# A change to a kernel

A Trainium2 kernel in Tile. Each change is traced through the code before it is run; then its result is given, and at the end why.

## The inputs

From the reference program:

~~~python
D_MODEL = 1024
BATCH = 1
SEQ = 256
DEPTH = 2
N_MIXERS = 2
N_POOL_LAYERS = (DEPTH + 1) // 2
N_MOBA_LAYERS = DEPTH // 2
POOL_WINDOWS = (2, 4, 8, 16)
N_POOL_GROUPS = len(POOL_WINDOWS)
POOL_GROUP = D_MODEL // N_POOL_GROUPS
HEAD_DIM = 64
N_HEADS = D_MODEL // HEAD_DIM
MOBA_BLOCK = 256
MOBA_TOPK = 3
Q_CHUNK = 128
NUM_BUCKETS = 32
MAX_DISTANCE = 1024
D_FF = 4 * D_MODEL
EPS = 1e-6
DEPTH_2 = 1
D_CONV = 1024
CONV_K = 31
D_RNN = 1280
LRU_HEADS = 16
LRU_BLOCK = D_RNN // LRU_HEADS
LRU_CONV_K = 4
LRU_C = 8.0
D_FF_2 = ((int(math.ceil(8 * D_MODEL / 3)) + 255) // 256) * 256
IN_SPLITS = (2 * D_CONV, D_RNN, D_RNN, D_MODEL, D_MODEL)
D_IN = sum(IN_SPLITS)
_drawn_inputs = setup_inputs
def setup_inputs(seed=0):
    out = dict(first_inputs(seed))
    for name, value in second_inputs(seed + 1).items():
        if name != "x":
            out[name + "_2"] = value
    return out
def setup_inputs(seed=0):
    import zlib
    import numpy as np
    out = dict(_drawn_inputs(seed))
    spreads = {}
    factors = {'norm_mix': 7.384,
     'norm_mlp': 3.835,
     'pool_scale': 3.608,
     'norm1_g_2': 4.959,
     'b_in_2': 3.388,
     'conv_dw_b_2': 12.495,
     'conv_ln_g_2': 142.965,
     'conv_ln_b_2': 132.477,
     'conv_b_out_2': 92.867,
     'lru_conv_b_2': 12.586,
     'lru_ba_2': 55.546,
     'lru_bx_2': 46.045,
     'norm2_g_2': 17.816,
     'norm_f_g_2': 23.239}
    for name, (base, spread) in spreads.items():
        noise = np.random.default_rng([zlib.crc32(name.encode()), seed]).standard_normal(out[name].shape)
        drawn = base * np.exp(spread * noise) if base else spread * noise
        out[name] = __import__('jax').numpy.asarray(drawn.astype(out[name].dtype))
    for name, factor in factors.items():
        out[name] = (out[name] * factor).astype(out[name].dtype)
    return out
~~~

## The kernel

This version passes the check below. Parts that the changes do not touch are left out, as marked.

~~~python
from contextlib import ExitStack
import numpy as np
import concourse.bass as bass
import concourse.tile as tile
from concourse import mybir
from concourse._compat import with_exitstack
F32 = mybir.dt.float32
F32R = mybir.dt.float32r
AF = mybir.ActivationFunctionType
ALU = mybir.AluOpType
AX = mybir.AxisListType
P = 128
S = 256
D = 1024
KD = 8
EPS = 1e-6
NH = 16
MASKED = -1e30
BUCKET_STARTS = [*range(16), 16, 21, 27, 35, 46, 59, 77, 99, 128, 166, 216]
RC = 10
DIAG = [(m, k) for b in (0, 5) for m in range(b, b + 5) for k in range(b, b + 5)
        if any(max(128 * m, 80 * h) < min(128 * m + 128, 80 * h + 80)
               and max(128 * k, 80 * h) < min(128 * k + 128, 80 * h + 80) for h in range(16))]
ND = len(DIAG)
SEAMS = [(slice(0, 32), slice(64, P)), (slice(0, 64), slice(96, P)), (slice(0, 32), slice(64, P)), (slice(0, 64), slice(96, P))]
VEC_PARTS = [
    ("b_mod0", 48), ("b_mod1", 48), ("norm_mix0", 8), ("norm_mix1", 8), ("norm_mlp0", 8), ("norm_mlp1", 8),
    ("pool_scale", 8), ("norm_final", 8), ("c", 8), ("norm1", 8), ("b_in", 52), ("conv_b", 8), ("ln_g", 8),
    ("ln_b", 8), ("conv_b_out", 8), ("lru_conv_b", 10), ("lru_conv_w", 40), ("lru_ba", 10), ("lru_bx", 10),
    ("lam", 10), ("norm2", 8), ("norm_f", 8), ("conv_w", 248),
]
VOFF = {}
_o = 0
for _n, _w in VEC_PARTS:
    VOFF[_n] = (_o, _w)
    _o += _w
NV = _o
NCST = 128 + 16 + 1
BG = (11, 15, 2, 10)
HP = 2000
EARLY_AT = (3, 4, 5, 5, 6, 7, 7, 8, 9, 9, 10, 11, 11, 12, 13, 13)
BIAS_AT = 8
OUT = (1, 2, 2, 3)
ND0 = 4
LOADS = "c0 c1 u0 c2 u1 c3 u2 s0 u3 s1 s2 s3"
PROG = "u0.0 u0.1 c2 r e u0.2 u1.0 u1.1 c3 u1.2 e u0.3 u1.3 s0 u2.0 e u2.1 u2.2 u2.3 s1 u3.0 e s2 u3.1 e u3.2 s3 u3.3 e"
SHARE0 = -1
WAIT = (8, 14)
SEQ = ("u4 u5 d0 d1 d2 d3 " + " ".join(f"u{u} d{u - 2}" for u in range(6, 16))).split()
RING = (0,)
NREL, NPOOL, RA, RB, N2, RF = 1, 4, 6, 14, 8, 2
SHARE = (1, 3, 1, 3, 3, 0)
class Stream:
    def __init__(self, tc, pools, raw_bufs, part_bufs, order_after):
        self.tc, self.nc, self.pools, self.order_after = tc, tc.nc, pools, order_after
        self.after, self.last, self.hold = (None, None), None, False
        self.order, self.raw, self.parts, self.at = [], {}, {}, {}
        self.raw_bufs, self.part_bufs = raw_bufs, part_bufs
        self.keep, self.kept, self.urgent = set(), {}, (8, 15)
        self.placed, self.ring = {}, 0
        self.loaded = self.split_next = 0
        self.pool_share = self.pool_next = 0
        self.halves = 0
    def add(self, key, src, kind="split", width=2048, placed=False):
        self.order.append((key, src, kind, width))
        if placed:
            self.placed[key] = None
    def _load(self):
        key, src, kind, width = self.order[self.loaded]
        if key in self.placed:
            t = self.placed[key](f"raw{self.loaded}")
        else:
            t = self.pools["raw"].tile([P, 2048], F32, tag="raw", name=f"raw{self.loaded}")
            self.at[key] = self.ring
            self.ring += 1
        self.nc.sync.dma_start(t[:, :width], src)
        self.raw[key] = t
        self.loaded += 1
    def _split(self):
        i = self.split_next
        self.split_next += 1
        key, src, kind, width = self.order[i]
        if kind != "split":
            return
        with self.tc.high_priority(HP if i in self.urgent else 0):
            self._split_unit(i, key)
    def _split_unit(self, i, key):
        raw = self.raw.pop(key)
        if key in self.keep:
            self.kept[key] = raw
        got = []
        for j in range(2):
            piece = raw[:, j * 1024:(j + 1) * 1024]
            hi = self.pools["hi"].tile([P, 1024], F32R, tag="hi", name=f"hi{i}_{j}")
            lo = self.pools["lo"].tile([P, 1024], F32R, tag="lo", name=f"lo{i}_{j}")
            i_hi = self.nc.scalar.copy(hi, piece)
            if i in self.urgent:
                self.last_urgent = (i_hi, i_hi)
            self.halves += 1
            e = self.nc.gpsimd if self.halves % 3 < self.pool_share or self.pool_next > 0 or (self.pool_share < 0 and j and i not in self.urgent) else self.nc.vector
            self.pool_next -= 1
            i_lo = e.tensor_sub(lo, piece, hi.bitcast(F32))
            for ins, other in zip((i_hi, i_lo), self.after):
                if other is not None and ins.ins.engine == other.ins.engine:
                    self.order_after(ins.ins, other.ins)
            self.last = (i_hi, i_lo)
            got.append((hi, lo))
        self.parts[key] = got
    def release(self, pool_next=0):
        if self.hold:
            self.hold = False
            self.pool_next = pool_next
            self.pump()
    def pump(self):
        more = True
        while more:
            more = False
            if self.loaded < len(self.order) and self._room(self.order[self.loaded][0]):
                self._load()
                more = True
            if not self.hold and self.split_next < self.loaded and (self.order[self.split_next][2] != "split"
                                                  or 2 * len(self.parts) + 2 <= self.part_bufs):
                self._split()
                more = True
    def _room(self, key):
        if key in self.placed:
            return self.placed[key] is not None
        held = [self.at[key] for have in (self.raw, self.kept) for key in have if key in self.at]
        return len(held) < self.raw_bufs
    def whole(self, key):
        return self.kept[key] if key in self.kept else self.raw[key]
    def drop(self, key):
        self.keep.discard(key)
        self.kept.pop(key, None)
        self.pump()
    def take(self, key):
        self.pump()
        if key in self.raw:
            return self.raw[key]
        got = self.parts[key]
        def block(j, n=1):
            hi, lo = got[j // 8]
            c = (j % 8) * P
            return hi[:, c:c + n * P], lo[:, c:c + n * P]
        return block
    def done(self, *keys):
        for key in keys:
            self.raw.pop(key, None)
            self.parts.pop(key, None)
        self.pump()
@with_exitstack
def blocks_kernel(ctx: ExitStack, tc: tile.TileContext, a: dict, out: bass.AP):
    nc = tc.nc
    V, A, T, G = nc.vector, nc.scalar, nc.tensor, nc.gpsimd
    NRAW, NPART = 5, 6
    const = ctx.enter_context(tc.tile_pool(name="const", bufs=1))
    raws = ctx.enter_context(tc.tile_pool(name="raws", bufs=NRAW))
    his = ctx.enter_context(tc.tile_pool(name="his", bufs=NPART))
    los = ctx.enter_context(tc.tile_pool(name="los", bufs=NPART))
    work = ctx.enter_context(tc.tile_pool(name="work", bufs=2))
    psum = ctx.enter_context(tc.tile_pool(name="psum", bufs=8, space=bass.MemoryType.PSUM))
    def bank(name):
        return psum.tile([P, 512], F32, tag="ps", name=name)
    vec = const.tile([P, NV], F32, name="vec")
    nc.sync.dma_start(vec, a["vec"])
    x = const.tile([P, KD, S], F32, name="x")
    nc.sync.dma_start(x, a["xT"])
    cst = const.tile([P, NCST], F32, name="cst")
    nc.sync.dma_start(cst, a["cst"])
    ident, pick = cst[:, :P], cst[:, P + 16:P + 17]
    ones = const.tile([P, P], F32, name="ones")
    V.memset(ones, 1.0)
    def col(name, j=0, n=1):
        o, w = VOFF[name]
        return vec[:, o + j:o + j + n]
    def order_after(ins, other):
        tc.add_manual_dep(ins, other.name, mybir.DependencyInfo(
            mybir.DependencyClass.NoSync, mybir.DependencyReason.DATA), reason="issue order")
    st = Stream(tc, {"raw": raws, "hi": his, "lo": los}, NRAW, NPART, order_after)
    background = []
    groups = [[], []]
    def grouped(ins):
        for other in groups[-2]:
            order_after(ins.ins, other.ins)
        groups[-1].append(ins)
    def next_group():
        groups.append([])
    def run_background(n):
        for _ in range(min(n, len(background))):
            background.pop(0)()
    last_mm, pinned = [None], [None]
    def pin(ins):
        if pinned[0] is not None:
            if pinned[0] is not True:
                order_after(ins.ins, pinned[0].ins)
            pinned[0] = ins
        return ins
    def in_place(ins):
        if last_mm[0] is not None:
            order_after(ins.ins, last_mm[0].ins)
    def mm3(ps, w, act, j, start, stop):
        wh, wl = w
        hi, lo = act
        pin(T.matmul(ps, wh, hi[:, j, :], start=start, stop=False, skip_group_check=True))
        pin(T.matmul(ps, wh, lo[:, j, :], start=False, stop=False, skip_group_check=True))
        last_mm[0] = pin(T.matmul(ps, wl, hi[:, j, :], start=False, stop=stop, skip_group_check=True))
    def unit_mm(key, ps, act, k_major=False, between=None, keep=False):
        block = st.take(key)
        order = [(m, k) for k in range(KD) for m in range(2)] if k_major else [(m, k) for m in range(2) for k in range(KD)]
        for n, (m, k) in enumerate(order):
            if between and n in between:
                between[n]()
            mm3(ps[:, m * S:(m + 1) * S], block(m * 8 + k), act, k, k == 0 and m == 0, k == 7)
        if not keep:
            st.done(key)
    def split_tiles(pool, n, name, tag="", bufs=1):
        hi = pool.tile([P, n, S], F32R, tag="act_hi" + tag, name=name + "_hi", bufs=bufs)
        lo = pool.tile([P, n, S], F32R, tag="act_lo" + tag, name=name + "_lo", bufs=bufs)
        return hi, lo
    class Outer:
        def __init__(self, keys, done, name):
            self.keys, self.done, self.i, self.name = keys, done, 0, name
            self.ps = None
        def start(self):
            if self.ps is None:
                self.ps = [bank(f"{self.name}{q}") for q in range(4)]
        def region(self, m):
            return self.ps[m % 4][:, (m // 4) * S:(m // 4 + 1) * S]
        def step(self, act, base):
            self.start()
            block = st.take(self.keys[self.i])
            for k in range(2):
                for m in range(8):
                    mm3(self.region(m), block(k * 8 + m), act, base + k, self.i == 0 and k == 0 and m < 4, False)
            st.done(self.keys[self.i])
            self.i += 1
        def last_two(self, acts, bases, between=None, hold=False):
# ... lines 238 to 241 left out
            for m in range(8):
                for q in range(2):
                    for k in range(2):
                        mm3(self.region(m), blocks[q](k * 8 + m), acts[q], bases[q] + k, False, q == 1 and k == 1)
                with tc.high_priority(HP), tc.issue_after(ahead[0].ins), tc.issue_after(ahead[1].ins):
                    self.done(m, self.region(m))
                if m == 1 and between:
                    between()
            st.done(*keys)
    class SumSq:
        def __init__(self, name):
            self.name, self.acc, self.count = name, None, 0
        def add(self, src, scale=1.0, behind=None):
            c = self.count
            self.count += 1
            with tc.high_priority(HP):
                sq = work.tile([P, S], F32, tag="sq", name=f"sq_{self.name}{c}", bufs=3)
                A.activation(sq, src, AF.Square, scale=scale)
                if c == 1:
                    self.acc = self.last
                elif c > 1:
                    acc = work.tile([P, S], F32, tag="sa", name=f"sa_{self.name}{c}")
                    ins = V.tensor_add(acc, self.acc, self.last)
                    if behind is not None:
                        order_after(ins.ins, behind.ins)
                    self.acc = acc
                self.last = sq
        def total(self, merged=True):
            with tc.high_priority(HP):
                self.ps = bank("ss_" + self.name)
                parts = [self.acc, self.last]
                if merged:
                    acc = work.tile([P, S], F32, tag="sa", name=f"sa_{self.name}8")
                    V.tensor_add(acc, self.acc, self.last)
                    parts = [acc]
                for s_ in parts:
                    for c in range(2):
                        in_place(pin(T.matmul(self.ps[:, c:c + 1], s_[:, c * P:(c + 1) * P], ones[:, :1],
                                              start=c == 0 and s_ is parts[0], stop=s_ is parts[-1],
                                              skip_group_check=True)))
        def inverse_root(self, eps=EPS):
            with tc.high_priority(HP):
                m = work.tile([P, 2], F32, tag="rs_m", name="rs_m" + self.name)
                V.tensor_scalar(m, self.ps[:, :2], 1.0 / D, eps, op0=ALU.mult, op1=ALU.add)
                w = work.tile([P, 2], F32, tag="rs_w", name="rs_w" + self.name)
                V.reciprocal(w, m)
                r = work.tile([P, 2], F32, tag="rs_r", name="rs_r" + self.name)
                root = A.activation(r, w, AF.Sqrt)
                st.after = (root, st.after[1])
            return r
    def spread(r, name, release=True):
        with tc.high_priority(HP):
            dg = work.tile([P, 2, P], F32, tag="dg", name="dg" + name)
            ps = bank("bc_" + name)
            for q in range(2):
                st.after = (st.after[0], V.tensor_scalar(dg[:, q, :], ident, r[:, q:q + 1], None, op0=ALU.mult))
                in_place(pin(T.matmul(ps[:, q * P:(q + 1) * P], ones, dg[:, q, :], start=q == 0, stop=True,
                                      skip_group_check=True)))
        if release:
            st.release()
        return ps[:, :S]
    SH1, SC1, G1, SH2, SC2, G2 = range(6)
    def add_mod(l, p, units=range(4)):
        for u in units:
            st.add(("mod", l, p, u), a["w_mod_rows"][l * 6 + p - 5, u], "mod")
    def add_quarter(q, *pieces):
        for p in pieces:
            st.add(("mod", 0, p, q), a["w_mod_cols"][p, q], "mod")
    def add_units(name, n, l=None):
        for u in range(n):
            st.add((name, u), a[name][u])
    st.keep = {("w_qk", 0), ("up1", 0), ("up1", 1)} | {("up0", u) for u in range(ND0)}
# ... lines 314 to 318 left out
    for load in LOADS.split():
        n = int(load[1:])
        if load[0] == "u":
            st.add(("up0", n), a["w_up"][0, n], placed=n not in RING)
        else:
            add_quarter(n, SC2 if load[0] == "c" else SH2)
    early = [(l, p, u) for l, p in ((0, G2), (1, SH1), (1, SC1), (1, SC2)) for u in range(4)]
    EARLY = {u: [] for u in range(18)}
# ... lines 327 to 367 left out
    ca = const.tile([P, KD, 32], F32, name="ca")
    csil = const.tile([P, KD], F32, name="csil")
    A.activation(csil, col("c", 0, 8), AF.Silu)
    V.tensor_copy(ca, csil.unsqueeze(2).broadcast_to((P, KD, 32)))
    modc = [const.tile([P, 48], F32, name=f"modc{l}") for l in range(2)]
    mod_ps, mod_acc = {}, {}
    rows = []
    def mod_quarter(p, q):
        w = st.take(("mod", 0, p, q))
        ps = bank(f"modq{p}{q}")
        for k in range(KD):
            g = slice(32 * (k % 4), 32 * (k % 4) + 32)
            pin(T.matmul(ps[g, :S], ca[:, k, :], w[:, k * S:(k + 1) * S], start=k < 4, stop=k >= 4,
                         skip_group_check=True))
        st.done(("mod", 0, p, q))
        with tc.high_priority(HP):
            row = rows[0].tile([P, S], F32, tag="mrow", name=f"modrow{p}{q}", bufs=2)
            A.copy(row, ps[:, :S])
        def end():
            with tc.high_priority(HP):
                pt = bank(f"modt{p}{q}")
                for h in range(2):
                    pin(T.matmul(pt[:, h:h + 1], row[:, h * P:(h + 1) * P], pick, start=h == 0, stop=True,
                                 skip_group_check=True))
                j = p * 8 + 2 * q
                V.tensor_tensor(modc[0][:, j:j + 2], pt[:, :2], col("b_mod0", j, 2), op=ALU.add)
        return end
    def mod_unit_v(pool, l, p, u):
        w = st.take(("mod", l, p, u))
        if u == 0:
            mod_acc[l, p] = pool.tile([P, 1024], F32, tag="kept", name=f"macc{l}{p}", bufs=2 if pool is mp0 else 1)
        acc = mod_acc[l, p]
        for k in range(2):
            c = csil[:, 2 * u + k:2 * u + k + 1]
            if u == 0 and k == 0:
                V.tensor_scalar(acc, w[:, :1024], c, None, op0=ALU.mult)
            else:
                V.scalar_tensor_tensor(acc, w[:, k * 1024:(k + 1) * 1024], c, acc, op0=ALU.mult, op1=ALU.add)
        st.done(("mod", l, p, u))
    def mod_sum_v(l, p):
        ps = mod_ps[l, p] = bank(f"mod{l}{p}")
        for q in range(4):
            T.matmul(ps[32 * q:32 * q + 32, :S], ones[:, :32], mod_acc[l, p][:, q * S:(q + 1) * S], start=True, stop=True,
                     skip_group_check=True)
    def mod_finish(l, p):
        row = work.tile([P, S], F32, tag="ht", name=f"modrow{l}{p}")
        V.tensor_copy(row, mod_ps[l, p][:, :S])
        pt = bank(f"modt{l}{p}")
        for h in range(2):
            T.transpose(pt[:, h * P:(h + 1) * P], row[:, h * P:(h + 1) * P], ident)
        V.tensor_tensor(
            modc[l][:, p * 8:(p + 1) * 8].rearrange("p (q h) -> p q h", h=2),
            pt[:, :S].rearrange("p (h q r) -> p q h r", h=2, q=4)[:, :, :, 0],
            col(f"b_mod{l}", p * 8, 8).rearrange("p (q h) -> p q h", h=2), op=ALU.add)
    def shift_bias(key, l, p, acc, ks=range(KD), first=True, last=True):
        w = st.whole(key).rearrange("p (m k c) -> p m k c", m=2, k=KD)
        for k in ks:
            if first and k == ks[0]:
                V.tensor_scalar(acc, w[:, :, k, :], mod_col(l, p, k), None, op0=ALU.mult)
            else:
                V.scalar_tensor_tensor(acc, w[:, :, k, :], mod_col(l, p, k), acc, op0=ALU.mult, op1=ALU.add)
        if last:
            st.drop(key)
    def shift_sum(acc, name):
        ps = bank("sb_" + name)
        for m in range(2):
            T.matmul(ps[:, m:m + 1], acc[:, m, :], ones[:, :1], start=m == 0, stop=True, skip_group_check=True)
        b = const.tile([P, 2], F32, name="sb_" + name)
        V.tensor_copy(b, ps[:, :2])
        return b
    def scale_split(dst, k, g):
        A.activation(dst[0][:, k, :], x[:, k, :], AF.Copy, scale=g[:, k:k + 1])
        return V.scalar_tensor_tensor(dst[1][:, k, :], x[:, k, :], g[:, k:k + 1], dst[0][:, k, :].bitcast(F32),
                                      op0=ALU.mult, op1=ALU.subtract)
    def lagged(m, ins, dst, g):
        for k in range(m - 1, m + (m == 7)):
            if k >= 0:
                order_after(scale_split(dst, k, g).ins, ins.ins)
    def scale_cols(name, l, p):
        g = const.tile([P, 8], F32, name=f"gs_{name}")
        V.scalar_tensor_tensor(g, modc[l][:, p * 8:(p + 1) * 8], 1.0, col(name, 0, 8), op0=ALU.add, op1=ALU.mult)
        return g
    def mod_col(l, p, j):
        return modc[l][:, p * 8 + j:p * 8 + j + 1]
    def scaled(dst, k, rs, g):
        with tc.high_priority(HP):
            V.scalar_tensor_tensor(dst, x[:, k, :], g[:, k:k + 1], rs, op0=ALU.mult, op1=ALU.mult)
    def shifted(act, k, t, l, p):
        with tc.high_priority(HP):
            A.activation(act[0][:, k, :], t, AF.Identity, bias=mod_col(l, p, k))
            V.scalar_tensor_tensor(act[1][:, k, :], t, mod_col(l, p, k), act[0][:, k, :].bitcast(F32), op0=ALU.add,
                                   op1=ALU.subtract)
    fb = ctx.enter_context(tc.tile_pool(name="fb", bufs=1))
    dram = ctx.enter_context(tc.tile_pool(name="scratch", bufs=1, space=bass.MemoryType.DRAM))
    pl = ExitStack()
    pp = pl.enter_context(tc.tile_pool(name="pp", bufs=1))
    rows.append(pp)
    ss = SumSq("a0")
    for k in range(KD):
        ss.add(x[:, k, :])
    ends = [mod_quarter(SH1, 0)]
    ss.total(False)
    ends.append(mod_quarter(SC1, 0))
    ends.pop(0)()
    rs0 = pp.tile([P, S], F32, name="rs0")
    V.tensor_copy(rs0, spread(ss.inverse_root(), "a0"))
    pooled = [pp.tile([P, KD, S], F32, name=f"pool_{n}") for n in ("x", "m")]
    def window_means(gi, wn):
        hp = pp.tile([P, 2, 16 + S], F32, tag="hp", name=f"hp{gi}", bufs=2)
        V.memset(hp[:, :, :16], 0.0)
        kk = slice(2 * gi, 2 * gi + 2)
        V.tensor_tensor(hp[:, :, 16:], x[:, kk, :], rs0.unsqueeze(1).broadcast_to((P, 2, S)), op=ALU.mult)
        A.copy(pooled[0][:, kk, :], hp[:, :, 16:])
        cur, lo_c, step = hp, 0, 1
        while step < wn:
            nx = pp.tile([P, 2, 16 + S], F32, tag="win", name=f"win{gi}_{step}", bufs=2)
            lo_c += step
            V.tensor_tensor(nx[:, :, lo_c:], cur[:, :, lo_c:], cur[:, :, lo_c - step:16 + S - step], op=ALU.add)
            cur, step = nx, 2 * step
        V.tensor_scalar(pooled[1][:, kk, :], cur[:, :, 16:], 1.0 / wn, None, op0=ALU.mult)
        for k in range(2):
            V.tensor_mul(pooled[1][:, 2 * gi + k, :wn], cur[:, k, 16:16 + wn], cst[:, P:P + wn])
    st.pool_share = SHARE0
    for gi, wn in enumerate((2, 4, 8, 16)):
        window_means(gi, wn)
    gq = const.tile([P, 3, 8], F32, name="gq")
    def quarter_factor(i, q, name, p):
        j = p * 8 + 2 * q
        V.scalar_tensor_tensor(gq[:, i, 2 * q:2 * q + 2], modc[0][:, j:j + 2], 1.0, col(name, 2 * q, 2), op0=ALU.add,
                               op1=ALU.mult)
    pool_hl = split_tiles(pp, 8, "pooled")
    def pool_inputs(q):
        quarter_factor(0, q, "norm_mix0", SC1)
        kk = slice(2 * q, 2 * q + 2)
        for k in (2 * q, 2 * q + 1):
            for t in pooled:
                i = A.activation(t[:, k, :], t[:, k, :], AF.Identity, scale=gq[:, 0, k:k + 1], bias=mod_col(0, SH1, k))
                if q == 3:
                    order_after(i.ins, st.last[0].ins)
        i = V.tensor_sub(pooled[1][:, kk, :], pooled[1][:, kk, :], pooled[0][:, kk, :])
        if q == 3:
            order_after(i.ins, st.last[1].ins)
        A.copy(pool_hl[0][:, kk, :], pooled[1][:, kk, :])
        V.tensor_sub(pool_hl[1][:, kk, :], pooled[1][:, kk, :], pool_hl[0][:, kk, :].bitcast(F32))
    for q in range(1, 4):
        for p in (SH1, SC1):
            ends.append(mod_quarter(p, q))
            ends.pop(0)()
            if p == SH1:
                pool_inputs(q - 1)
    ends.pop(0)()
    pool_inputs(3)
    ss = SumSq("b0")
    block = st.take(("w_pool", 0))
    ends.append(mod_quarter(G1, 0))
    for q in range(4):
        ps = bank(f"pool{q}")
        for m in range(2):
            for k in range(2):
                mm3(ps[:, m * S:(m + 1) * S], block(q * 4 + m * 2 + k), pool_hl, 2 * q + k, m == 0 and k == 0, k == 1)
        if q == 3:
            st.done(("w_pool", 0))
        ends.append(mod_quarter(G1, q + 1) if q < 3 else mod_quarter(SC2, 0))
        ends.pop(0)()
        j = G1 * 8 + 2 * q
        V.tensor_mul(gq[:, 1, 2 * q:2 * q + 2], modc[0][:, j:j + 2], col("pool_scale", 2 * q, 2))
        for m in range(2):
            k = 2 * q + m
            V.scalar_tensor_tensor(x[:, k, :], ps[:, m * S:(m + 1) * S], gq[:, 1, k:k + 1], x[:, k, :],
                                   op0=ALU.mult, op1=ALU.add)
            ss.add(x[:, k, :])
    pinned[0] = True
    ends.append(mod_quarter(SC2, 1))
    ends.pop(0)()
    ss.total(False)
    ends.pop(0)()
    for q in range(2):
        quarter_factor(2, q, "norm_mlp0", SC2)
    pl.close()
    bp = ExitStack()
    bpool = bp.enter_context(tc.tile_pool(name="bp", bufs=1))
    mps = ExitStack()
    mp0 = mps.enter_context(tc.tile_pool(name="mp0", bufs=2))
    spots = [n for n in range(ND0) if n not in RING]
    for i, n in enumerate(spots):
        where = (mp0, "kept") if i < 2 else (bpool, "bias")
        st.placed["up0", n] = lambda name, w=where: w[0].tile([P, 2048], F32, tag=w[1], name=name, bufs=2)
    st.pump()
    rows[0] = mp0
    part = split_tiles(fb, 8, "hs_mlp0", "A")
    act = split_tiles(fb, 8, "h_mlp0", "B")
    first_ps = {}
    sums = [(mp0 if u < ND0 - 2 else fb).tile([P, 2, P], F32, tag=("sums", "sacc")[u >= ND0 - 2], name=f"sums{u}",
                                              bufs=(ND0 - 2, 2)[u >= ND0 - 2]) for u in range(ND0)]
    known, through = [], set()
    def scale_known(q):
        if q > 1:
            quarter_factor(2, q, "norm_mlp0", SC2)
        for k in (2 * q, 2 * q + 1):
            with tc.high_priority(HP):
                scale_split(part, k, gq[:, 2, :])
    def shift_units():
        for u in sorted(first_ps):
            for q in known:
                if u < ND0 and (u, q) not in through:
                    shift_bias(("up0", u), 0, SH2, sums[u], (2 * q, 2 * q + 1), q == known[0], len(known) == 4 and q == known[-1])
                    through.add((u, q))
    def shift_known(q):
        known.append(q)
        shift_units()
        for k in (2 * q, 2 * q + 1):
            t = work.tile([P, S], F32, tag="ht", name=f"ht_mlp0{k}")
            scaled(t, k, root, gq[:, 2, :])
            shifted(act, k, t, 0, SH2)
    after_end = []
    for q in range(2):
        scale_known(q)
    root = const.tile([P, S], F32, name="root")
    def flush():
        while ends:
            ends.pop(0)()
            after_end.pop(0)()
    for token in PROG.split():
        if token == "e":
            flush()
            continue
        if token == "r":
            V.tensor_copy(root, spread(ss.inverse_root(), "b0"))
            continue
        kind, n, *q = token[0], *map(int, token[1:].split("."))
        if kind in "cs":
            ends.append(mod_quarter((SH2, SC2)[kind == "c"], n))
            after_end.append(lambda n=n, f=(shift_known, scale_known)[kind == "c"]: f(n))
            continue
        if n not in first_ps:
            first_ps[n] = bank(f"up0_{n}")
        block = st.take(("up0", n))
        for k in (2 * q[0], 2 * q[0] + 1):
            for m in range(2):
                mm3(first_ps[n][:, m * S:(m + 1) * S], block(m * 8 + k), part, k, k == 0 and m == 0, k == 7)
        if q[0] == 3:
            st.done(("up0", n))
        shift_units()
    def position_rows(mp):
        relx = mp.tile([33, NH], F32, tag="t512", name="relx")
        G.memset(relx, MASKED)
        G.dma_start(relx[:32, :], a["rel"])
        oneh = mp.tile([33, 384], F32, tag="t512", name="oneh")
        G.dma_start(oneh, a["oneh"])
        bps = bank("bias_rows")
        T.matmul(bps[:NH, :384], relx, oneh, start=True, stop=True)
        brow = mp.tile([NH, 384], F32, tag="q512", name="brow")
        V.tensor_copy(brow, bps[:NH, :384])
        d1 = dram.tile([NH, 384], F32, name="d1")
        G.dma_start(d1, brow)
        for h in range(2):
            t = bpool.tile([P, 8, 256], F32, tag="bias", name=f"bias{h}", bufs=2)
            G.dma_start(t, bass.AP(tensor=d1.tensor, offset=d1.offset + h * 8 * 384, ap=[[1, P], [384, 8], [1, 256]]))
            bias.append(t)
    bias = []
    def backwards(ap):
        return ap.rearrange("p (c s) -> p c s", c=2)[:, :, ::-1]
    def hidden_evac(mp, ps, name, root=None, b=None):
        t = mp.tile([P, 512], F32, tag="t512", name="relu" + name)
        if b is None:
            A.activation(t, ps, AF.Relu)
        else:
            for m in range(2):
                c = slice(m * S, (m + 1) * S)
                V.tensor_tensor(t[:, c], ps[:, c], root, op=ALU.mult)
                A.activation(t[:, c], t[:, c], AF.Relu, bias=b[:, m:m + 1])
        q = mp.tile([P, 512], F32, tag="q512", name="relusq" + name)
        V.tensor_mul(q, t, t)
        hi, lo = split_tiles(mp, 2, "hid" + name, bufs=3)
        A.activation(hi.rearrange("p a b -> p (a b)"), t, AF.Square)
        V.tensor_sub(lo.rearrange("p a b -> p (a b)"), q, hi.rearrange("p a b -> p (a b)").bitcast(F32))
        return hi, lo
    def mlp(l, mp, act, after, extras, hold, first=None):
        def done(m, ps):
            after(m, V.scalar_tensor_tensor(x[:, m, :], ps, mod_col(l, G2, m), x[:, m, :], op0=ALU.mult, op1=ALU.add))
        hid = {}
        down = Outer([(f"down{l}", u) for u in range(16)], done, f"down{l}")
        def waiting(n):
            for u in sorted(first_ps):
                if u <= n:
                    if u == 0:
                        flush()
                        shift_units()
                    hid[u] = hidden_evac(mp, first_ps.pop(u), f"0_{u}", root, shift_sum(sums[u], f"up0_{u}"))
        for token in SEQ if l == 0 else [t for u in range(16) for t in (f"u{u}", f"d{u - 2}")[:1 + (u >= 2)]]:
            u = int(token[1:])
            if token[0] == "d":
# ... lines 660 to 662 left out
                continue
            ps = bank(f"up{l}_{u}")
            if first and u < first[0]:
                unit_mm((f"up{l}", u), ps, first[1], u == 0, None if u else first[2])
# ... lines 667 to 681 left out
    sq0 = fb.tile([P, 2, P], F32, tag="sacc", name="sacc", bufs=2)
# ... lines 683 to 696 left out
    def after0(m, i):
        if m == 0:
            xg0.extend(split_tiles(fb, 8, "xg_mix1", "A"))
        ss.add(x[:, m, :], 1.0, i)
        lagged(m, i, xg0, gmix[0])
    mlp(0, mp0, act, after0, extras0, True)
    mps.close()
    at = ExitStack()
    ap = at.enter_context(tc.tile_pool(name="ap", bufs=1))
    ssa = ss
    act = split_tiles(fb, 8, "h_mix1", "B")
    def mix1_root():
        V.tensor_copy(root, spread(ssa.inverse_root(), "a1", False))
        for k in range(KD):
            if k == NREL:
                st.release(NPOOL)
            t = work.tile([P, S], F32, tag="ht", name=f"ht_mix1{k}")
            scaled(t, k, root, gmix[0])
            shifted(act, k, t, 1, SH1)
    qks = {}
    st.pool_share = 2
    ps = bank("qkp0")
    unit_mm(("w_qk", 0), ps, xg0, True, {RA: ssa.total, RB: mix1_root})
    b = shift_sum(sq0, "qk0")
    qk = qks[0] = ap.tile([P, 2, S], F32, tag="qk", name="qk0", bufs=2)
    z = ap.tile([P, S], F32, name="q0")
# ... lines 723 to 727 left out
    vt = ap.tile([P, 2, D], F32, name="vt")
    vps = [bank(f"v{q}") for q in range(4)]
    for u in range(4):
        block = st.take(("w_v", u))
# ... lines 732 to 749 left out
    def add_attn(m, ps):
        if m == 0:
            xg1.extend(split_tiles(fb, 8, "xg_mlp1", "B"))
        i = V.scalar_tensor_tensor(x[:, m, :], ps, mod_col(1, G1, m), x[:, m, :], op0=ALU.mult, op1=ALU.add)
        ss.add(x[:, m, :], 1.0, i)
        lagged(m, i, xg1, g)
# ... lines 756 to 758 left out
    def scores(u):
        qk = qks.pop(u)
        sp = [bank(f"s{u}_{h}") for h in range(2)]
        for q, cq in enumerate(cuts):
            for h in range(2):
                r = slice(64 * h, 64 * h + 64)
                T.matmul(sp[h][:, cq], qk[r, 0, q * P:(q + 1) * P], qk[r, 1, :P + q * P], start=q == 0, stop=True,
                         skip_group_check=True)
        for h in range(2):
            hd = 2 * u + h
            e = es[hd] = ap.tile([P, 384], F32, tag="e", name=f"e{hd}", bufs=4)
            mx = ap.tile([P, 8], F32, tag="mx", name=f"mx{hd}", bufs=4)
            for q, cq in enumerate(cuts):
                V.tensor_tensor(e[:, cq], sp[h][:, cq], bias[hd // 8][:, hd % 8, (1 - q) * P:], op=ALU.add)
                V.tensor_reduce(mx[:, q:q + 1], e[:, cq], axis=AX.X, op=ALU.max, negate=True)
            for q, cq in enumerate(cuts):
                last_exp[0] = A.activation(e[:, cq], e[:, cq], AF.Exp, bias=mx[:, q:q + 1],
# ... lines 776 to 779 left out
    def turn(u):
        for h in range(2):
            hd = 2 * u + h
            e = es.pop(hd)
            pt = bank(f"pt{hd}")
            for c in range(3):
                T.transpose(pt[:, c * P:(c + 1) * P], e[:, c * P:(c + 1) * P], ident)
            pTs[hd] = ap.tile([P, 384], F32, tag="pT", name=f"pT{hd}", bufs=3)
            A.copy(pTs[hd], pt[:, :384])
    def weigh(u):
        po = bank(f"po{u}")
        pT = [pTs.pop(2 * u + h) for h in range(2)]
        for c in range(2):
            for h in range(2):
                hd = 2 * u + h
                r = slice(64 * h, 64 * h + 64)
                T.matmul(po[r, c * P:S], vt[:, c, hd * 64:(hd + 1) * 64], pT[h][:, c * S:S + c * P], start=c == 0,
                         stop=c == 1, skip_group_check=True)
        o_hi, o_lo = (backwards(o[:, u, :]) for o in o_hl)
        po = po[:, :S].rearrange("p (c s) -> p c s", c=2)
        A.copy(o_hi, po)
        V.tensor_sub(o_lo, po, o_hi.bitcast(F32))
    for u in range(8):
        if u >= 1:
            ps = bank(f"qkp{u}")
            unit_mm(("w_qk", u), ps, act, False, {13: lambda: turn(u - 2)} if u >= 2 else None)
            qk = qks[u] = ap.tile([P, 2, S], F32, tag="qk", name=f"qk{u}", bufs=2)
            A.activation(backwards(qk[:, 0, :]), ps[:, :S].rearrange("p (c s) -> p c s", c=2), AF.Copy, scale=0.125)
            A.copy(qk[:, 1, :], ps[:, S:])
        if u >= 1:
# ... lines 810 to 818 left out
    sl = const.tile([P, 6, RC], F32, name="sl")
    lam = col("lam", 0, RC)
    order_after(V.tensor_scalar(sl[:, 0, :], lam, -1.0, None, op0=ALU.mult).ins, last_exp[1].ins)
    V.tensor_tensor(sl[:, 1, :], lam, sl[:, 0, :], op=ALU.min)
    order_after(A.activation(sl[:, 1, :], sl[:, 1, :], AF.Exp).ins, last_exp[0].ins)
    V.tensor_scalar(sl[:, 2, :], sl[:, 1, :], 2.0, None, op0=ALU.add)
    V.reciprocal(sl[:, 2, :], sl[:, 2, :])
# ... lines 826 to 844 left out
    sh = [fb.tile([P, 2, P], F32, tag="sacc", name=f"sacc{u}", bufs=2) for u in range(2)]
    for u in range(2):
        shift_bias(("up1", u), 1, SH2, sh[u])
    weigh(7)
    wo.last_two((o_hl, o_hl), (4, 6), None, True)
    at.close()
    bp.close()
    ssb = ss
    st.pool_share = 0
    act = split_tiles(fb, 8, "h_mlp1", "A")
    def mlp1_root():
        V.tensor_copy(root, spread(ssb.inverse_root(), "b1", False))
        for k in range(KD):
            if k == NREL:
                st.release(NPOOL)
            t = work.tile([P, S], F32, tag="ht", name=f"ht_mlp1{k}")
            scaled(t, k, root, g)
            shifted(act, k, t, 1, SH2)
    gn = const.tile([P, 8], F32, name="gn")
    V.tensor_mul(gn, col("norm_final", 0, 8), col("norm1", 0, 8))
    def extras1(mp, u):
        if 3 <= u < 7:
            mod_unit_v(mp, 1, G2, u - 3)
        if u == 7:
            mod_sum_v(1, G2)
        if u == 8:
            mod_finish(1, G2)
        if u == 1:
            root_weights()
    ss = SumSq("f1")
    wn = const.tile([P, 8], F32, name="wn")
    def root_weights():
        wt = work.tile([P, 8], F32, tag="wt", name="wt")
        wr = work.tile([P, 8], F32, tag="wt", name="wr")
        order_after(V.tensor_mul(wt, col("norm_final", 0, 8), col("norm_final", 0, 8)).ins, st.after[1].ins)
        V.tensor_scalar(wt, wt, EPS, None, op0=ALU.add)
        order_after(A.activation(wn, wt, AF.Sqrt).ins, st.after[0].ins)
        V.reciprocal(wr, wn)
        V.tensor_mul(wr, wr, wt)
        V.tensor_add(wn, wn, wr)
        V.tensor_scalar(wn, wn, 0.5, None, op0=ALU.mult)
    xg = []
    def after1(m, i):
        if m == 0:
            xg.extend(split_tiles(fb, 8, "xg", "B"))
        ss.add(x[:, m, :], wn[:, m:m + 1], i)
        lagged(m, i, xg, gn)
    with tc.tile_pool(name="mp1", bufs=2) as mp1:
        mlp(1, mp1, act, after1, extras1, False, (2, xg1, {RA: ssb.total, RB: mlp1_root}, sh, lambda: root))
    st.pool_share = SHARE[0]
    sbs = ExitStack()
    sb = sbs.enter_context(tc.tile_pool(name="sb", bufs=1))
    act_in = split_tiles(fb, 8, "h_in", "A")
    r1 = sb.tile([P, S], F32, name="r1")
    rr = sb.tile([P, S], F32, name="rr")
    rx_ps = []
    def in_root():
        V.tensor_copy(rr, spread(ss.inverse_root(EPS * EPS), "in"))
        for k in range(KD):
            t = work.tile([P, S], F32, tag="ht", name=f"ht_in{k}")
            scaled(t, k, rr, gn)
            A.copy(act_in[0][:, k, :], t)
            V.tensor_sub(act_in[1][:, k, :], t, act_in[0][:, k, :].bitcast(F32))
    for u in range(2):
        rx_ps.append(bank(f"rx{u}"))
        unit_mm(("w_rx", u), rx_ps[u], xg, u == 0, ({6: ss.total}, {RF: in_root})[u])
    def in_unit(key, name, k_major=False):
        ps = bank(name)
        unit_mm(key, ps, act_in, k_major)
        return ps.rearrange("p (m s) -> p m s", m=2)
    up = sb.tile([P, KD, 30 + S], F32, tag="tD", name="up")
    V.memset(up[:, :, :30], 0.0)
    cv = sb.tile([P, KD, S], F32, name="cv")
    xr = sb.tile([P, RC, 3 + S], F32, tag="tA", name="xr")
    V.memset(xr[:, :, :3], 0.0)
    xb = fb.tile([P, RC, S], F32, tag="act_hiB", name="xb", bufs=1)
    conv_ps = {}
    def conv_begin(j):
        conv_ps[j] = bank(f"conv{j}")
        A.activation(conv_ps[j][:, :S], up[:, j, :S], AF.Identity, scale=col("conv_w", j * 31), bias=col("conv_b", j))
    def conv_tap(j, k):
        ps = conv_ps[j][:, :S]
        V.scalar_tensor_tensor(cv[:, j, :] if k == 30 else ps, up[:, j, k:k + S], col("conv_w", j * 31 + k), ps,
                               op0=ALU.mult, op1=ALU.add)
    def residual(k):
        V.scalar_tensor_tensor(x[:, k, :], x[:, k, :], col("norm_final", k), r1, op0=ALU.mult, op1=ALU.mult)
    for u in range(5):
        if u < 2:
            z = sb.tile([P, 2, S], F32, tag=("tB", "tC")[u], name=f"rxz{u}")
# ... lines 934 to 937 left out
        for m in range(2):
            j = 2 * u + m
            A.activation(xr[:, j, 3:], z[:, m, :], AF.Identity, bias=col("b_in", 16 + j))
            A.activation(xb[:, j, :], xr[:, j, :S], AF.Identity, scale=col("lru_conv_w", j * 4), bias=col("lru_conv_b", j))
            for k in range(1, 4):
                V.scalar_tensor_tensor(xb[:, j, :], xr[:, j, k:k + S], col("lru_conv_w", j * 4 + k), xb[:, j, :],
                                       op0=ALU.mult, op1=ALU.add)
    ra = sb.tile([P, RC, S], F32, tag="tB", name="ra")
    ii = sb.tile([P, RC, S], F32, tag="tC", name="ii")
    def gates(which, half):
        dst, bias_name = ((ra, "lru_ba"), (ii, "lru_bx"))[which]
        w = st.take(("w_gate", 2 * which + half))
        ps = {}
        base = 5 * half
        def block(m, k, rows, cols, start, stop):
            c = (DIAG.index((m, k)) - half * (ND // 2)) * P
            T.matmul(ps[m][cols, :S], w[rows, c + cols.start:c + cols.stop], xb[rows, k, :], start=start, stop=stop,
                     skip_group_check=True)
        every = slice(0, P)
        for m in range(base, base + 5):
            ps[m] = bank(f"gate{which}_{m}")
            block(m, m, every, every, True, m == base + 4)
            if m > base:
                low, high = SEAMS[m - base - 1]
                block(m - 1, m, low, high, False, m - 1 == base)
                block(m, m - 1, high, low, False, False)
                grouped(A.activation(dst[:, m - 1, :], ps[m - 1][:, :S], AF.Sigmoid, bias=col(bias_name, m - 1)))
        m = base + 4
        grouped(A.activation(dst[:, m, :], ps[m][:, :S], AF.Sigmoid, bias=col(bias_name, m)))
        st.done(("w_gate", 2 * which + half))
    st.pool_share = SHARE[1]
    for u in range(8):
        z = in_unit(("w_glu", u), f"glu{u}")
        sg = work.tile([P, S], F32, tag="ht", name=f"sg{u}")
# ... lines 972 to 979 left out
    th = sb.tile([P, RC, S], F32, tag="tA", name="th")
    def pr(m):
        return slice(2 * m, 2 * m + 2)
    def lru_a(m):
        for j in (2 * m, 2 * m + 1):
            grouped(A.activation(th[:, j, :], ra[:, j, :], AF.Tanh, scale=sl[:, 4, j:j + 1]))
        V.tensor_mul(ii[:, pr(m), :], ii[:, pr(m), :], xb[:, pr(m), :])
    def lru_b(m):
        for j in (2 * m, 2 * m + 1):
            grouped(A.activation(ra[:, j, :], ra[:, j, :], AF.Exp, scale=sl[:, 5, j:j + 1]))
        A.activation(xb[:, pr(m), :], ra[:, pr(m), :], AF.Square)
        V.scalar_tensor_tensor(th[:, pr(m), :], xb[:, pr(m), :], 1.0, th[:, pr(m), :], op0=ALU.add, op1=ALU.mult)
    def lru_c(m):
        grouped(A.activation(th[:, pr(m), :], th[:, pr(m), :], AF.Sqrt))
        V.tensor_mul(ii[:, pr(m), :], ii[:, pr(m), :], th[:, pr(m), :])
        for j in (2 * m, 2 * m + 1):
            V.tensor_tensor_scan(xb[:, j, :], ra[:, j, :], ii[:, j, :], 0.0, op0=ALU.mult, op1=ALU.add)
    def lru_d(m):
        for j in (2 * m, 2 * m + 1):
            grouped(A.activation(rgl[:, j, :], rgl[:, j, :], AF.Gelu_apprx_tanh))
# ... lines 1000 to 1003 left out
    rgl = fb.tile([P, RC, S], F32, tag="act_loB", name="rgl", bufs=1)
    st.pool_share = SHARE[2]
# ... lines 1006 to 1009 left out
        for _ in range(5):
# ... lines 1011 to 1014 left out
    gg = [sb.tile([P, KD, S], F32, tag=t, name=f"gg{t}") for t in ("tA", "tG")]
    p_hl = [sb.tile([P, RC, S], F32R, tag=t, name=f"p_{n}") for n, t in (("hi", "tB"), ("lo", "tC"))]
    def prod(m):
        V.tensor_mul(xb[:, pr(m), :], xb[:, pr(m), :], rgl[:, pr(m), :])
        A.copy(p_hl[0][:, pr(m), :], xb[:, pr(m), :])
        V.tensor_sub(p_hl[1][:, pr(m), :], xb[:, pr(m), :], p_hl[0][:, pr(m), :].bitcast(F32))
    st.pool_share = SHARE[3]
# ... lines 1022 to 1028 left out
    st.pool_share = SHARE[4]
# ... lines 1030 to 1034 left out
    lru_out.step(p_hl, 2)
    lnps = bank("lnsum")
    for j in range(KD):
        T.matmul(lnps[:, :S], ones, cv[:, j, :], start=j == 0, stop=j == 7)
    mean = sb.tile([P, S], F32, name="mean")
    A.activation(mean, lnps[:, :S], AF.Copy, scale=1.0 / D)
    ss = SumSq("ln")
    for j in range(KD):
# ... lines 1043 to 1050 left out
    for j in range(KD):
        V.tensor_mul(cv[:, j, :], cv[:, j, :], rs)
        t = work.tile([P, S], F32, tag="ht", name=f"ut{j}")
        A.activation(t, cv[:, j, :], AF.Silu, scale=col("ln_g", j), bias=col("ln_b", j))
        A.copy(u_hl[0][:, j, :], t)
        V.tensor_sub(u_hl[1][:, j, :], t, u_hl[0][:, j, :].bitcast(F32))
    m_hl = [sb.tile([P, KD, S], F32R, tag=t, name=f"m_{n}") for n, t in (("hi", "tB"), ("lo", "tC"))]
    def mix_in(m, ps):
        t = work.tile([P, S], F32, tag="ht", name=f"mt{m}")
        V.scalar_tensor_tensor(t, ps, col("conv_b_out", m), gg[0][:, m, :], op0=ALU.add, op1=ALU.mult)
        V.tensor_add(t, t, gg[1][:, m, :])
        A.copy(m_hl[0][:, m, :], t)
        V.tensor_sub(m_hl[1][:, m, :], t, m_hl[0][:, m, :].bitcast(F32))
    st.pool_share = SHARE[5]
# ... lines 1065 to 1078 left out
    def add_mix(m, ps):
        i = V.tensor_add(x[:, m, :], x[:, m, :], ps)
        A.activation(act[0][:, m, :], x[:, m, :], AF.Copy, scale=col("norm2", m))
        V.scalar_tensor_tensor(act[1][:, m, :], x[:, m, :], col("norm2", m), act[0][:, m, :].bitcast(F32), op0=ALU.mult,
                               op1=ALU.subtract)
        ss.add(x[:, m, :], 1.0, i)
# ... lines 1085 to 1090 left out
    fp = ctx.enter_context(tc.tile_pool(name="fp", bufs=2))
    r2 = fp.tile([P, S], F32, name="r2", bufs=1)
    ss = SumSq("fin")
    xo = fp.tile([P, KD, S], F32, name="xo", bufs=1)
    def add_ffn(m, ps):
        i = V.tensor_add(x[:, m, :], x[:, m, :], ps)
        ss.add(x[:, m, :], 1.0, i)
        A.activation(xo[:, m, :], x[:, m, :], AF.Copy, scale=col("norm_f", m))
    def get_r2():
        V.tensor_copy(r2, spread(sn.inverse_root(), "n2"))
# ... lines 1101 to 1103 left out
    def ffn_evac(u, ps):
# ... lines 1105 to 1107 left out
        z = fp.tile([P, 2, S], F32, tag="fz", name=f"fz{u}")
        V.tensor_tensor(z, ps.rearrange("p (m s) -> p m s", m=2), r2.unsqueeze(1).broadcast_to((P, 2, S)), op=ALU.mult)
        s_ = fp.tile([P, S], F32, tag="fs", name=f"fs{u}")
        i = A.activation(s_, z[:, 0, :], AF.Silu)
        if u == 21:
            order_after(A.activation(wn[:, :1], wn[:, :1], AF.Sqrt).ins, i.ins)
        t = fp.tile([P, S], F32, tag="ft", name=f"ft{u}")
        V.tensor_mul(t, s_, z[:, 1, :])
        A.copy(cur[0][:, u % 2, :], t)
        V.tensor_sub(cur[1][:, u % 2, :], t, cur[0][:, u % 2, :].bitcast(F32))
    for u in range(23):
        if u < 22:
            ps = bank(f"ff{u}")
            unit_mm(("w_13", u), ps, act, u == 0, ({14: sn.total}, {N2: get_r2})[u] if u < 2 else None)
            pend.append((u, ps))
# ... lines 1123 to 1135 left out
def lay_out(inp):
    f = lambda n: np.asarray(inp[n], dtype=np.float32)
    def cols(v):
        return v.reshape(-1, P).T
    def mo(w):
        m = w.shape[1] // 256
        return w.reshape(8, P, m, 2, P).transpose(2, 1, 3, 0, 4).reshape(m, P, 2048)
    def pair(w, v):
        m = w.shape[1] // P
        return np.stack([w.reshape(8, P, m, P), v.reshape(8, P, m, P)]).transpose(3, 2, 0, 1, 4).reshape(m, P, 2048)
    def ko(w):
        return w.reshape(-1, 2, P, 1024).transpose(0, 2, 1, 3).reshape(-1, P, 2048)
# ... lines 1148 to 1166 left out
    for j in range(384):
        dist = 255 - j
        b = 32 if dist < 0 else max(i for i, s0 in enumerate(BUCKET_STARTS) if s0 <= dist)
        oneh[b, j] = 1.0
    gate = np.zeros((4, P, 13, P), np.float32)
# ... lines 1172 to 1199 left out
def kernel(**inputs):
# ... lines 1201 to 1205 left out
    for name, v in lay_out(inputs).items():
        v = np.ascontiguousarray(v)
        arrays[f"in_{name}_dram"] = v
        args[name] = nc.dram_tensor(f"in_{name}_dram", v.shape, mybir.dt.from_np(v.dtype), kind="ExternalInput").ap()
    out = nc.dram_tensor("out_0_dram", (P, KD, S), F32, kind="ExternalOutput").ap()
# ... lines 1211 to 1216 left out
~~~

## The check

Each version is built for the chip and then run in the instruction-level simulator with its race detector on. The run must end, and the outputs must be finite and agree with the reference within bounds. A version can fail by a data race, a semaphore race, a deadlock, NaN or inf, wrong values, a read of memory that it has not written, or a refusal by the build. The simulator fills memory that was never written with NaN and refuses most reads of bytes that still belong to an earlier tile. Tile gives a tile its slot at its first write; tiles of one tag take their slots in the order in which the code first writes them, while other ready work may be reordered; a deadlock over slots is found when the kernel is built. The race detector takes semaphore waits and drains, with what follows from them, as order. Queue order serves between TensorE's matmuls and transposes, except in the row-tile case below; on another engine it does not order a compute instruction's write after an earlier compute instruction's read, whatever the distance. It also counts as data races, when nothing orders them, two engines on one PSUM bank and 32-partition quadrant, reads included; two matmuls from different row tiles of one tiling mode into one bank and quadrant; and two Pool instructions in which different Q7 cores both read or both write the same 16 partitions, the cores being counted from each operand's start partition. A wait on an engine's compute instruction covers its earlier compute instructions. Most reads of SBUF or PSUM bytes last written under another tensor's name are refused, padding included.

## Change 1, to the kernel above

~~~diff
--- before.py
+++ after.py
@@ -43,7 +43,8 @@
 OUT = (1, 2, 2, 3)
 ND0 = 4
 LOADS = "c0 c1 u0 c2 u1 c3 u2 s0 u3 s1 s2 s3"
-PROG = "u0.0 u0.1 c2 r e u0.2 u1.0 u1.1 c3 u1.2 e u0.3 u1.3 s0 u2.0 e u2.1 u2.2 u2.3 s1 u3.0 e s2 u3.1 e u3.2 s3 u3.3 e"
+PROG = "c2 u0.0 e u0.1 u0.2 u1.0 c3 u1.1 e r u1.2 u0.3 s0 u1.3 e u2.0 u2.1 s1 u2.2 e s2 u2.3 e s3 u3.0 e u3.1 u3.2 u3.3"
+WARM = 0
 SHARE0 = -1
 WAIT = (8, 14)
 SEQ = ("u4 u5 d0 d1 d2 d3 " + " ".join(f"u{u} d{u - 2}" for u in range(6, 16))).split()
@@ -435,8 +436,10 @@
         b = const.tile([P, 2], F32, name="sb_" + name)
         V.tensor_copy(b, ps[:, :2])
         return b
-    def scale_split(dst, k, g):
-        A.activation(dst[0][:, k, :], x[:, k, :], AF.Copy, scale=g[:, k:k + 1])
+    def scale_split(dst, k, g, behind=None):
+        i = A.activation(dst[0][:, k, :], x[:, k, :], AF.Copy, scale=g[:, k:k + 1])
+        if behind is not None:
+            order_after(i.ins, behind.ins)
         return V.scalar_tensor_tensor(dst[1][:, k, :], x[:, k, :], g[:, k:k + 1], dst[0][:, k, :].bitcast(F32),
                                       op0=ALU.mult, op1=ALU.subtract)
     def lagged(m, ins, dst, g):
@@ -565,7 +568,7 @@
             quarter_factor(2, q, "norm_mlp0", SC2)
         for k in (2 * q, 2 * q + 1):
             with tc.high_priority(HP):
-                scale_split(part, k, gq[:, 2, :])
+                scale_split(part, k, gq[:, 2, :], st.last_urgent[0])
     def shift_units():
         for u in sorted(first_ps):
             for q in known:
@@ -587,6 +590,10 @@
         while ends:
             ends.pop(0)()
             after_end.pop(0)()
+    if WARM:
+        warm = bank("warm")
+        for _ in range(WARM):
+            pin(T.matmul(warm[:, :S], ident, x[:, 0, :], start=True, stop=True, skip_group_check=True))
     for token in PROG.split():
         if token == "e":
             flush()
~~~

### Trace

1. The diff, hunk by hunk.
 - `PROG` is reordered: `c2 u0.0 e ... s3 u3.0 e u3.1 u3.2 u3.3`. It drives the banks `up0_n`, `modq`, `modt` and `bc_b0`, the tiles `part`, `act`, `root` and `sums`, and the stream's `take`/`done` order. `WARM = 0` is new.
 - `scale_split` gains `behind=None` and, if it is given, an order edge on its ACT instruction.
 - `scale_known` passes `st.last_urgent[0]`.
 - An `if WARM:` block would take a bank `warm` and issue matmuls into it.

2. Is every token still present exactly once, in a legal accumulation order? u0 runs 0,1,2 and later 3; u1 runs 0, 1, 2, 3; u2 and u3 run 0 to 3 in order. c2, c3, s0 to s3 and r each occur once. `mm3` gets start `k == 0 and m == 0` and stop `k == 7`. Within a bank the start matmul comes first: k=0, m=0 clears the bits of the whole 2 KiB bank, and the m=1 columns then find clear bits and overwrite. The Trainium skill's PSUM page states that rule. u0 and u1 interleave, but `first_ps[n] = bank(f"up0_{n}")` gives each its own bank, so neither start clears the other's bits. This closes.

3. Does each `u n.q` read `part` columns that are already written? `scale_known(0)` and `scale_known(1)` run before PROG and fill k 0 to 3, which covers u0.0, u0.1, u1.0 and u1.1. c2 is ended by the first `e`, which comes after u0.0 and before u0.2; `after_end` then calls `scale_known(2)`, so k 4 and 5 exist for u0.2 and u1.2. c3 ends at the second `e`, and u1.2, u0.3 and u1.3 come after it. `quarter_factor(2, 2, ...)` runs inside `scale_known` after `end()` has written that quarter of `modc[0]`. No column is read before its writer.

4. `ends` and `after_end` are popped in pairs. Are they aligned? The code before PROG appends `mod_quarter(SC2, 1)`, pops c0's end, calls `ss.total`, and pops c1's end, so `ends` is empty at the start. Every c/s token appends one entry to each list. Each `e` then meets exactly one entry. At the end of PROG both lists are empty, so the later `flush()` in `waiting` has nothing to do.

5. `root` is now written later. `r` stands after c3's `e`; the first reader is `shift_known(0)`, at the `e` after `s0 u1.3`. `V.tensor_copy(root, ...)` is traced before it. `ss` is still the b0 object at that point, and `ss_b0` was filled by `ss.total(False)`. In `spread`, `in_place` and `pin` tie the matmuls to earlier traced matmuls only. Closed by the token order.

6. The shift sums. At `s0 ... e` known = [0] and `first_ps` holds 0 and 1. u2.0 is followed by `shift_units()`, which adds (2,0). s1's `e` adds q=1 for u0 to u2, and s2's adds q=2. `s3 u3.0`: after u3.0, `shift_units()` adds u3 for q = 0, 1, 2, first flag true at `known[0]`. The `e` makes known four long; q = 3 is done for u0 to u3 with last true, so `st.drop` runs for each. All 16 pairs are covered, with `through` preventing repeats. u3.1 comes after the drop of u3: does `take` still find it? The drop pops `kept` only; `parts` keeps u3 until `q[0] == 3` calls `st.done`. This closes.

7. Stream room. c2 is now taken before u0. With the placed callbacks set and `st.pump()` called, the loads go on as u0, c2, u1 (placed), c3, u2 (placed), s0, u3 (placed), s1. The ring holds u0, c2, c3, s0, s1 = 5, equal to `NRAW`. c2 done admits s2, c3 done admits s3, and s0 done admits the next. Each c/s is loaded before its take. Parts: u0, u1 and u2 make 2·3 = 6 halves = `NPART`; u3 is split when u0.3 calls `st.done`, long before u3.0. u2.0 starts after u0 and u1 are both done. Each reused raw, hi or lo slot belongs to a tile whose accessors are traced earlier.

8. Could the eight PSUM slots deadlock, since `ss_b0` now lives longer? Up to `r` the held banks are `ss_b0`, `up0_0` and `up0_1`, plus a `modq` or a `modt`, and `bc_b0` at `r`: at most 6 even if both mod banks overlap. After `r`, `ss_b0` and `bc_b0` are free, and the four `up0` banks plus `modq` and `modt` make 6. `modq` is released by `A.copy(row, ...)`, which is traced in the same call. Every wait for a slot therefore reaches earlier-traced work. At the end the four `up0` banks remain for `mlp`, whose lines are partly left out; that holding set is unchanged by the reorder.

9. The row tiles: `mrow` has bufs=2. Each `e` drains the one pending end before the next c/s, so at most one old row and one new row are live. `kept` takes u1 and u2 and `bias` takes u3; the later users of those tags come after the drops of step 6.

10. The new edge: is `st.last_urgent` set, and is its engine right? It is not initialised in `__init__`; `_split_unit` sets it when `i in self.urgent` = (8, 15). The lines with the first `st.add` calls are left out. The printed users are 8 SH1/SC1 quarters, then `w_pool`, four G1 quarters, c0, c1 and u0, which fits indices 8 = w_pool and 15 = u0. Both are split units, since `st.take(("w_pool", 0))` is called as a block. w_pool must be split before its use, so the attribute exists well before `scale_known(0)`.

11. Can that edge make a cycle? It runs from an ACT `activation` to an earlier-traced ACT `copy` of u0's second half, same engine, NoSync. That copy needs u0's DMA, a `hi` slot and `st.after` from a0; none of these needs `part`. The high priority of `scale_split` cannot lift it over the edge, and the data dependencies stay Tile's. `lagged` calls `scale_split(dst, k, g)` with the default, so nothing changes there.

12. `WARM` is 0, so the block adds no bank and no matmul. The new slots are all Tile-tracked, with no hand-written semaphore, and no new SBUF tile enters the space total.

13. Weighing: no fault was found on any traced path. The riskiest new access is u0.3 and u1.2 reading `part` columns that depend on c2 and c3; the two early `e` tokens close it, and `parts` keeping u3 closes the moved drop. What remains is the left-out `st.add` lines, which could upset step 10. The forecast is that the version passes.

Verdict before the run: it passes the check (chance of passing: 93 in 100).

### Result

The version passed the check.

## Why change 1 passed

A near version read memory that it had not written, or went out of bounds:

~~~text
RuntimeError: Attempt to read data for sbuf tensor root_637 (id: 127) accessed memory that's uninitialized
~~~

From that version to this one:

~~~diff
--- before.py
+++ after.py
@@ -44,5 +44,5 @@
 ND0 = 4
 LOADS = "c0 c1 u0 c2 u1 c3 u2 s0 u3 s1 s2 s3"
-PROG = "c2 u0.0 e u0.1 u0.2 u1.0 c3 u1.1 e u1.2 u0.3 s0 u1.3 e r u2.0 u2.1 s1 u2.2 e s2 u2.3 e s3 u3.0 e u3.1 u3.2 u3.3"
+PROG = "c2 u0.0 e u0.1 u0.2 u1.0 c3 u1.1 e r u1.2 u0.3 s0 u1.3 e u2.0 u2.1 s1 u2.2 e s2 u2.3 e s3 u3.0 e u3.1 u3.2 u3.3"
 WARM = 0
 SHARE0 = -1
~~~

The new `PROG` moves `r` from before the first `e` to after the second, so the riskiest point is the first reader of `root`. `r` runs `V.tensor_copy(root, spread(ss.inverse_root(), "b0"))`, the only printed write of `root` in this phase. `shift_known` reads it through `scaled(t, k, root, gq[:, 2, :])`, and `flush` calls `shift_known` only at an `e` that follows an `s` token. Here the order is `e r u1.2 u0.3 s0 u1.3 e`: the write is traced first, and s0's `e` reads afterwards. Tile takes dependencies from traced order, so the read waits for the write.

The near version has `s0 u1.3 e r`. Its third `e` runs `shift_known(0)` while no instruction has yet been traced that writes `root`. A write traced later cannot be a read's producer, so the read met unwritten bytes. The message names `root_637` and "uninitialized"; that the reader is the `scaled` call of `shift_known(0)` is likely, since the message does not name it. The moved `r` is the sole difference between the two versions. The deciding rule, a write traced before its first read, follows from the code and the message.

On a chip. No chip run of this version is shown, and a pass in the simulator leaves that open.

The trace in hindsight. Step 5 decided it: it placed `r` before s0's `e` and closed on token order, which is exactly what the near version breaks. Step 7's count of five ring entries is right: u0 leaves `raw` for `kept` but stays counted, and s1 is loaded while c2 still waits for its take. Its list of loads is loose at the start, since u0 and c2 were loaded before that `st.pump()`; loading had stopped only at u1, whose callback was still `None`, and the conclusion is unaffected. Step 10 rested on left-out `st.add` lines for indices 8 and 15, and step 8 leaves `mlp` unseen. The pass settles for the simulator that `last_urgent` is set before use and that no slot deadlock arises. Step 11's absence of a cycle is settled likewise.

To carry over. When a token schedule that drives tracing is reordered, find for each tile written by a moved token the first token whose deferred callback reads it, and check that the write is traced before that callback is flushed.
